# A change to a kernel

A Trainium2 kernel in raw Bass for eight cores. Each change is traced through the code before it is run; then its result is given, and at the end why.

## The inputs

From the reference program:

~~~python
D_MODEL = 1024
BATCH = 1
SEQ = 512
DEPTH = 2
CHUNK = 64
EPS = 1e-6
N_A_LAYERS = DEPTH // 2
N_B_LAYERS = DEPTH - N_A_LAYERS
SSM_EXPAND = 2
D_INNER = SSM_EXPAND * D_MODEL
SSM_HEAD_DIM = 64
N_SSM_HEADS = D_INNER // SSM_HEAD_DIM
N_SSM_GROUPS = 8
HEADS_PER_GROUP = N_SSM_HEADS // N_SSM_GROUPS
D_STATE = 128
SSM_CONV = 4
D_CONV_CH = D_INNER + 2 * N_SSM_GROUPS * D_STATE
D_IN_PROJ = D_INNER + D_CONV_CH + N_SSM_HEADS
ATT_HEAD_DIM = 64
N_Q_HEADS = D_MODEL // ATT_HEAD_DIM
N_KV_HEADS = 4
Q_PER_KV = N_Q_HEADS // N_KV_HEADS
Q_DIM = N_Q_HEADS * ATT_HEAD_DIM
KV_DIM = N_KV_HEADS * ATT_HEAD_DIM
WINDOW = 128
WINDOW_CHUNKS = WINDOW // CHUNK
D_FF = 2816
FFN_CONV = 3
kernel_name = "yoco_mamba2_swa_sink_convffn"
~~~

The reference program's inputs, by name, type and shape, before any split over the cores:

~~~text
x: float32 [1, 512, 1024]
a_norm_pre: float32 [1, 1024]
a_in_proj: float32 [1, 1024, 6176]
a_conv_w: float32 [1, 4, 4096]
a_conv_b: float32 [1, 4096]
a_dt_bias: float32 [1, 32]
a_a_log: float32 [1, 32]
a_d_skip: float32 [1, 32]
a_gate_norm: float32 [1, 2048]
a_out_proj: float32 [1, 2048, 1024]
a_norm_post: float32 [1, 1024]
kv_norm: float32 [1024]
w_kv: float32 [1024, 512]
b_kv: float32 [512]
b_norm_pre: float32 [1, 1024]
w_q: float32 [1, 1024, 1024]
b_q: float32 [1, 1024]
sinks: float32 [1, 16]
w_o: float32 [1, 1024, 1024]
b_o: float32 [1, 1024]
b_norm_post: float32 [1, 1024]
f_norm_pre: float32 [2, 1024]
f_up: float32 [2, 1024, 5632]
f_conv_w: float32 [2, 3, 5632]
f_conv_b: float32 [2, 5632]
f_down: float32 [2, 2816, 1024]
f_norm_post: float32 [2, 1024]
~~~

## The kernel

This version passes the check below. Parts that the changes do not touch are left out, as marked.

~~~python
from contextlib import ExitStack
import numpy as np
import concourse.bass as bass
from concourse import mybir
from concourse.alu_op_type import AluOpType as ALU
F32, F32R = mybir.dt.float32, mybir.dt.float32r
ACT = mybir.ActivationFunctionType
AX_X = mybir.AxisListType.X
EXP_SET = "natural_log_exp_and_others"
P = 128
CORES = 8
DM, SEQ, EPS = 1024, 512, 1e-6
KT = DM // P
# ... lines 14 to 22 left out
HALVES = 4
DOWN_HALVES = 3
EARLY = 4
GATE0, GATES = 3, 17
OUT = CH
NQ = OUT + 2
PAD = P - NQ
NV = 3 * CH
NU = NV + 2
HALO = 4
NC_ = NU + HALO
W0, WC0, V0, Q0T = SEQ - NU, SEQ - NC_, SEQ - NV, SEQ - NQ
L2 = 3 * SC - W0
CS0 = 2 * SC - 1
NCS, CW = SEQ - CS0, W0 - CS0
OUT_K = DI // P
GROUP_SLABS = 6
N_IN = NG * GROUP_SLABS
OUT0 = N_IN
U0 = OUT0 + OUT_K
D0 = U0 + 2 * FT
KV0 = D0 + FT
Q_FIRST = 6
KS0 = KV0 + Q_FIRST
VS0 = KV0 + KT + 2
O0 = VS0 + 2
U1 = O0 + KT
D1 = U1 + 2 * FT
N_SLABS = D1 + FT
# ... lines 52 to 58 stand in the diff
HALF_BANKS = ((7, 4), (5, 6))
VALUE_BANKS = ((5, 6), (2, 3))
MIX_BANKS = (0, 1)
APART_BANKS = (0, 3)
QUERY_BANKS = (2, 5)
MORE0 = OUT0 + RING
FURTHER0 = KV0 + RING + MORE
PLACES, _order = [], list(range(RING))
for _n in range(N_SLABS):
    if _n == MORE0:
        _order = [RING + i for i in range(MORE)] + _order
    if _n == FURTHER0:
        _order = [RING + MORE + i for i in range(FURTHER)] + _order
    _place = _order.pop(0)
    _held = [m for m in range(_n) if PLACES[m][0] == _place]
    PLACES.append((_place, _held[-1] if _held else None, len(_held) + 1))
    _order.append(_place)
_cols, _n = {}, 0
for _name, _count in (("a_pre", KT), ("a_conv", 4 * 32), ("a_convb", 32), ("a_gate", OUT_K), ("a_post", KT),
                      ("kvn", KT), ("b_kv", 4), ("b_pre", KT), ("b_q", KT), ("b_o", KT), ("b_post", KT),
                      ("f_pre", 2 * KT), ("f_conv", 2 * 3 * 2 * FT), ("f_convb", 2 * 2 * FT), ("f_post", 2 * KT)):
    _cols[_name] = _n
    _n += _count
COL, N_COLS = _cols, _n
def split_order(n):
    return n // GROUP_SLABS * 3 + n % GROUP_SLABS if n < N_IN and n % GROUP_SLABS < 3 else None
def gate_split(n):
    p = (n - U0) // 2
    return p - GATE0 if U0 <= n < D0 and (n - U0) % 2 == 0 and GATE0 <= p < GATE0 + GATES else None
# ... lines 88 to 107 left out
def sp_program(k, sp):
    def slab(n):
        place, before, _ = PLACES[n]
        if before is not None and split_order(before) is not None:
            sp.wait_ge(*k.lo_ready(before))
        elif before is not None and gate_split(before) is not None:
            sp.wait_ge(k.dlo_done, gate_split(before) + 1)
        elif before is not None and D0 <= before < KV0:
            sp.wait_ge(k.dlo_done, GATES + before - D0 + 1)
        elif before is not None:
            sp.wait_ge(k.slab_used, before + 1)
        elif n == MORE0:
            sp.wait_ge(k.slab_used, N_IN)
        elif n == FURTHER0:
            sp.wait_ge(k.slab_used, KV0)
        sp.dma_start(k.raw[place], k.d_slabs[n * P:(n + 1) * P, :]).then_inc(k.raw_loaded[place], 16)
# ... lines 124 to 129 left out
    slab(0)
    x_tiles(1, 2)
    slab(1)
    x_tiles(3, 4)
    slab(2)
# ... lines 135 to 141 left out
    for n in range(3, U0):
        slab(n)
    sp.dma_start(k.nsink[:, :], k.d_sinks.to_broadcast([NQ, 16])).then_inc(k.late_loaded, 16)
    sp.dma_start(k.amask[:, :], k.d_amask).then_inc(k.late_loaded, 16)
    sp.dma_start(k.colmask[:, :], k.d_colmask.to_broadcast([P, NQ])).then_inc(k.late_loaded, 16)
    sp.dma_start(k.rows[:, :], k.d_rows.to_broadcast([OUT, DM])).then_inc(k.late_loaded, 16)
    for n in range(U0, N_SLABS):
        slab(n)
    for half in range(2):
        sp.wait_ge(k.final_done, half + 1)
        t = slice(half * 512, (half + 1) * 512)
        sp.dma_start(k.d_out[:, t], k.down[:, half, :]).then_inc(k.stored, 16)
    sp.wait_ge(k.stored, 32)
def pool_program(k, pool):
    pool.memset(k.ones[:, :], 1.0).then_inc(k.ones_set, 1)
    pool.wait_ge(k.ones_set, 1)
    pool.affine_select(out=k.ident[:, :], in_=k.ones[:, :], compare_op=ALU.is_equal, fill=0.0,
                       base=0, pattern=[[1, P]], channel_multiplier=-1).then_inc(k.consts_ready, 1)
    pool.affine_select(out=k.tri[:, :], in_=k.ones[:, :], compare_op=ALU.is_ge, fill=0.0,
                       base=0, pattern=[[1, P]], channel_multiplier=-1).then_inc(k.consts_ready, 1)
    def add_squares(t, width):
        for c in range(1, KT):
            pool.wait_ge(k.bsq_done, 16 * t + KT + c + 1)
            if c > 1:
                pool.wait_ge(k.bsq_added, t * (KT - 1) + c - 1)
            before = k.stream_sums[:, 0:width] if c > 1 else k.sqs[:, 0, 0:width]
            pool.tensor_tensor(k.stream_sums[:, 0:width], before, k.sqs[:, c, 0:width], ALU.add).then_inc(k.bsq_added, 1)
    pool.wait_ge(k.slab_used, U0)
    pool.memset(k.o2[:, :, NQ:P], 0.0).then_inc(k.padded, 1)
    pool.memset(k.hs1[:, :, NQ:P], 0.0).then_inc(k.padded, 1)
    add_squares(0, NU)
# ... lines 173 to 179 stand in the diff
def low_slab(k, eng, n):
    i = split_order(n)
    eng.wait_ge(k.hi_act, i + 1)
    eng.tensor_tensor(k.wlo[i % HALVES][:, :], k.raw[PLACES[n][0]], k.whi[i % HALVES][:, :], ALU.subtract).then_inc(k.lo_ready(n)[0], 1)
def pe_program(k, pe):
    ps = k.ps
    def parts(n, c, w=P):
        s = split_order(n) % HALVES
        return k.whi[s][:, c * w:(c + 1) * w], k.wlo[s][:, c * w:(c + 1) * w]
    def full(n, c, bank):
        wh, wl = parts(n, c)
        pe.matmul(ps[:, bank, :], wh, k.hs[:, c, 0, :], start=(c == 0), stop=False)
        pe.matmul(ps[:, bank, :], wh, k.hs[:, c, 1, :], start=False, stop=False)
        return pe.matmul(ps[:, bank, :], wl, k.hs[:, c, 0, :], start=False, stop=(c == KT - 1))
    def window(n, c, bank):
        if n < GROUP_SLABS and n % GROUP_SLABS == 3:
            pe.wait_ge(k.window_done, c + 1)
        src = k.hw[:, c, :] if n % GROUP_SLABS == 3 else k.hw[:, c, HALO:]
        return pe.matmul(ps[:, bank, 0:src.shape[1]], weights(n, c), src, start=(c == 0), stop=(c == KT - 1))
    def slab_ready(n):
        if split_order(n) is not None:
            pe.wait_ge(*k.lo_ready(n))
        else:
            place, _, held = PLACES[n]
            pe.wait_ge(k.raw_loaded[place], 16 * held)
    def weights(n, c, w=P):
        return k.raw[PLACES[n][0]][:, c * w:(c + 1) * w]
    def slab(n, bank, block, between=None):
        slab_ready(n)
        for c in range(KT):
            last = block(n, c, bank)
            if between and c == KT // 2 - 1:
                between()
        last.then_inc(k.slab_used, 1)
    def first_slabs(jobs, parts_done, base, also=None, skew=0, lead=0):
        for step in range(KT + lead + skew * (len(jobs) - 1)):
            if step < KT:
                pe.wait_ge(parts_done, base + step + 1)
            if also:
                also(step)
            for j, (n, bank, block) in enumerate(jobs):
                c = step - lead - skew * j
                if not 0 <= c < KT:
                    continue
                if c == 0:
                    slab_ready(n)
                last = block(n, c, bank)
                if c == KT - 1:
                    last.then_inc(k.slab_used, 1)
    pe.wait_ge(k.ones_set, 1)
    pe.wait_ge(k.consts_ready, 2)
    def keep_clock(n, bank=7, at=0):
        for _ in range(n):
            last = pe.matmul(ps[:, bank, at:at + P], k.ones[:, :], k.ones[:, :], start=True, stop=True)
# ... lines 234 to 279 left out
    def ssd_5(g):
        pe.wait_ge(k.gsq_added, g + 1)
        pe.matmul(ps[:, 3, 0:NU], k.ones[:, :], k.gsq[0][:, :], start=True, stop=True).then_inc(k.gate_sums_ready, 1)
# ... lines 283 to 290 left out
    def in_proj_group(G):
        g = G - 1
        for j in range(GROUP_SLABS if G < NG else 2):
            n = G * GROUP_SLABS - 2 + j
            if n < GROUP_SLABS:
                slab(n, FIRST_BANKS[n], window)
# ... lines 297 to 306 left out
            slab(n, j % 3, window if j in (0, 1, 5) else full, first_turns if late and j == 3 else None)
# ... lines 308 to 316 left out
    def with_first_slabs(step):
# ... lines 318 to 324 left out
        if step == 0:
            keep_clock(WARM[5])
        if step == KT - 1:
            last.then_inc(k.dt_ready, 1)
        if step == SUM_STEP:
            pe.wait_ge(k.sq_added, KT)
            pe.matmul(ps[:, 6, :], k.ones[:, :], k.acc[:, :], start=True, stop=True).then_inc(k.sums_ready, 1)
    keep_clock(WARM[0])
    first_slabs([(j, FIRST_BANKS[j], full) for j in range(3)], k.lo_part_done, 0, with_first_slabs, 2, 1)
    slab(3, FIRST_BANKS[3], window)
# ... lines 335 to 340 left out
    def slab_rows(n, src, width):
        slab_ready(n)
        for m in range(KT):
            last = pe.matmul(ps[:, m, 0:width], weights(n, m), src, start=False, stop=False)
        last.then_inc(k.slab_used, 1)
    def tail_rows(n, srcs, width):
        for j in range(2):
            slab_ready(n + j)
        for m in range(KT):
            for j in range(2):
                last = pe.matmul(ps[:, m, 0:width], weights(n + j, m), srcs[j], start=False, stop=(j == 1))
                if m == KT - 1 and j == 0:
                    last.then_inc(k.slab_used, 1)
            last.then_inc(k.mix_ready if m < KT - 1 else k.slab_used, 1)
    pe.wait_ge(k.xbc_scaled, 4 * NG)
    for kk in range(EARLY):
        slab_ready(OUT0 + kk)
        pe.wait_ge(k.yn_done, kk + 1)
        out_part(kk, 2)
    keep_clock(WARM[3], 4)
    ssd_2(NG - 1)
    pe.wait_ge(k.z_scaled, 2 * NG)
    for kk in range(EARLY):
        out_part(kk, 0, 1)
        if kk == EARLY - 2:
            ssd_3(NG - 1)
            ssd_4(NG - 1)
    pe.wait_ge(k.y_done, 2 * NG - 1)
    for kk in range(EARLY):
        out_part(kk, 5, 7)
    ssd_5(NG - 1)
    pe.wait_ge(k.y_done, 2 * NG)
    for kk in range(EARLY):
        out_part(kk, 4, 6)
    pe.wait_ge(k.gate_copied, NG)
    for kk in range(EARLY):
        out_part(kk, 3).then_inc(k.slab_used, 1)
    for kk in range(EARLY, OUT_K - 2):
        pe.wait_ge(k.yn_done, kk + 1)
        slab_rows(OUT0 + kk, k.yn[:, kk, :], NU)
# ... lines 381 to 388 stand in the diff
    post_squares(0, NU)
    keep_clock(WARM[1], 7, 256).then_inc(k.warmed, 1)
    up = lambda n, c, bank: pe.matmul(ps[:, bank, 0:NU], weights(n, c), k.hs0[:, c, :], start=(c == 0), stop=(c == KT - 1))
    first_slabs([(U0 + j, j, up) for j in range(4)], k.part_done, 0, lambda step: step == KT and pre_squares(0, NU), 1)
    def gate_halves(p, bank):
        s = gate_split(U0 + 2 * p)
        if s == 0:
            pe.wait_ge(k.h0s_done, 8)
        pe.wait_ge(k.dlo_done, s + 1)
        for c in range(KT):
            wh, wl = (w[s % DOWN_HALVES][:, c * P:(c + 1) * P] for w in (k.dhi, k.dlo))
            both, high = k.h0s[:, c, :, :].rearrange("p s t -> p (s t)"), k.h0s[:, c, 0, :]
            end = c == KT - 1
            if not end:
                pe.matmul(ps[:, bank, 0:2 * NU], wh, both, start=(c == 0), stop=False)
            pe.matmul(ps[:, bank, 0:NU], wl, high, start=False, stop=False)
            if end:
                pe.matmul(ps[:, bank, 0:2 * NU], wh, both, start=False, stop=True).then_inc(k.slab_used, 1)
    for p in range(2, FT):
        if p >= 3:
            pe.wait_ge(k.u_done, p - 2)
        bank = 2 * (p % 3)
        if gate_split(U0 + 2 * p) is None:
            slab(U0 + 2 * p, bank, up)
        else:
            gate_halves(p, bank)
        slab(U0 + 2 * p + 1, bank + 1, up)
    last_up = [2 * (p % 3) + v for p in range(FT - 3, FT) for v in range(2)]
    def down_block(kk, m, start, stop):
        wh, wl = (w[(GATES + kk) % DOWN_HALVES][:, m * P:(m + 1) * P] for w in (k.dhi, k.dlo))
        pe.matmul(ps[:, m, 0:2 * NV], wh, k.f0[:, kk, :, :].rearrange("p s t -> p (s t)"), start=start, stop=False)
        return pe.matmul(ps[:, m, 0:NV], wl, k.f0[:, kk, 0, :], start=False, stop=stop)
    for kk in range(FT - 2):
        pe.wait_ge(k.f_lo_done, kk + 1)
        pe.wait_ge(k.dlo_done, GATES + kk + 1)
        for m in range(KT) if kk else (6, 7, *last_up):
            if kk == 0 and m in last_up[::2]:
                pe.wait_ge(k.u_done, FT - 2 + last_up.index(m) // 2)
            last = down_block(kk, m, kk == 0, False)
        last.then_inc(k.slab_used, 1)
    pe.wait_ge(k.f_lo_done, FT)
    pe.wait_ge(k.dlo_done, GATES + FT)
    for m in range(KT):
        last = down_block(FT - 2, m, False, False)
        if m == KT - 1:
            last.then_inc(k.slab_used, 1)
        down_block(FT - 1, m, False, True).then_inc(k.mix_ready if m < KT - 1 else k.slab_used, 1)
    kv = lambda n, c, bank: pe.matmul(ps[:, bank, 0:NV], weights(n, c), k.hk[:, c, :], start=(c == 0), stop=(c == KT - 1))
    def query_slab(t):
        n = KV0 + t if t < Q_FIRST else KV0 + t + 2
        slab_ready(n)
        for c in range(KT):
            if t == 0:
                pe.wait_ge(k.q_part_done, c + 1)
            last = pe.matmul(ps[:, QUERY_BANKS[t // 4] + t % 4 // 2, t % 2 * 2 * NQ:(t % 2 + 1) * 2 * NQ], weights(n, c), k.apart[:, c, :],
                             start=(c == 0), stop=(c == KT - 1))
        last.then_inc(k.slab_used, 1)
    pe.wait_ge(k.down_added, QUERY_BANKS[0] + 2)
    pe.wait_ge(k.q_h_done, KT)
    query_slab(0)
# ... lines 449 to 456 stand in the diff
        pe.wait_ge(k.kv_done, kt + 1)
        if u == 1:
            pe.wait_ge(k.kv_scaled, 2)
        if u >= 2:
            pe.wait_ge(k.masked, u - 1)
        if u == 3:
            pe.wait_ge(k.vtok_done, 1)
        for t in range(4):
            last = pe.matmul(ps[0:NQ, SCORE_BANKS[u][t // 2], (t % 2) * NV:(t % 2 + 1) * NV], k.qz[:, kt * 4 + t, h, :], k.kp[:, kt, :],
                             start=True, stop=True)
        last.then_inc(k.scores_ready, 1)
    def v_tokens():
        pe.wait_ge(k.masked, 2)
        pe.wait_ge(k.kv_done, 4)
        for kt in range(2):
            pe.transpose(ps[:, 4, kt * P:(kt + 1) * P], k.vp[:, kt, 0:P], k.ident[:, :])
            last = pe.transpose(ps[0:CH, 4, (2 + kt) * P:(3 + kt) * P], k.vp[:, kt, P:NV], k.ident[:, :])
        last.then_inc(k.vtok_ready, 1)
    def values(u):
        kt, h = u // 2, u % 2
        a, b = VALUE_BANKS[u % 2]
        pe.wait_ge(k.probs_done, u + 1)
        if u == 0:
            pe.wait_ge(k.qz_done, 4)
        if u == 1:
            pe.wait_ge(k.kv_scaled, 4)
        if u >= 2:
            pe.wait_ge(k.pta_done, u - 1)
            pe.wait_ge(k.ptb_done[0], u - 1)
        for t in range(4):
            c = slice(t * NQ, (t + 1) * NQ)
            pe.transpose(ps[:, a, c], k.probs[u][:, t, 0:P], k.ident[0:NQ, 0:NQ])
            last = pe.transpose(ps[0:CH, b, c], k.probs[u][:, t, P:NV], k.ident[0:NQ, 0:NQ])
        last.then_inc(k.pt_ready, 1)
    def mix_values(u):
        kt, h = u // 2, u % 2
        pe.wait_ge(k.pta_done, u + 1)
        pe.wait_ge(k.ptb_done[kt], h + 1)
        if h == 0:
            pe.wait_ge(k.masked, 3 + kt)
        r = slice(64 * h, 64 * h + 64)
        pe.matmul(ps[r, MIX_BANKS[kt], 0:4 * NQ], k.vtok[:, kt, r], k.pta[u % 2][:, :, :], start=True, stop=False)
        pe.matmul(ps[r, MIX_BANKS[kt], 0:4 * NQ], k.vtok[0:CH, 2 + kt, r], k.ptb[u % 2][:, :, :], start=False, stop=True).then_inc(k.o_ready, 1)
    def o_ready(kt):
        pe.wait_ge(k.o_done, kt + 1)
        if kt == 0:
            pe.wait_ge(k.masked, 4)
            pe.wait_ge(k.padded, 2)
        for j in range(4):
            slab_ready(O0 + 4 * kt + j)
    def o_columns(kt, *ms):
        for m in ms:
            for j in range(4):
                kk = 4 * kt + j
                last = pe.matmul(ps[:, HALF_BANKS[kt][m // 4], (m % 4) * P:(m % 4 + 1) * P], weights(O0 + kk, m), k.o2[:, kk, :],
                                 start=(j == 0), stop=(j == 3))
                if m == KT - 1:
                    last.then_inc(k.slab_used, 1)
# ... lines 515 to 524 stand in the diff
    v_tokens()
    values(0)
    values(1)
    scores(3)
    mix_values(0)
    mix_values(1)
    keep_clock(WARM[4], 3)
    o_ready(0)
    o_columns(0, 0, 1, 2, 3, 4, 5)
    values(2)
    values(3)
    o_columns(0, 6)
    mix_values(2)
    mix_values(3)
    o_columns(0, 7)
    o_ready(1)
    o_columns(1, *range(KT))
    def sum_squares(done, half, bank):
        pe.wait_ge(done, half + 1)
        for c in range(4 * half, 4 * half + 4):
            last = pe.matmul(ps[:, bank, 0:NQ], k.ones[:, :], k.sqs[:, c, 0:NQ], start=(c == 0), stop=(c == KT - 1))
        if half:
            last.then_inc(k.sq1_summed, 1)
    def up1_apart(i, cs):
        n = U1 + i
        slab_ready(n)
        for c in cs:
            if c % 4 == 0:
                pe.wait_ge(k.apart_done, c // 4 + 1)
            last = pe.matmul(ps[:, APART_BANKS[i % 2], i // 2 * 2 * NQ:(i // 2 + 1) * 2 * NQ], weights(n, c), k.apart[:, c, :],
                             start=(c == 0), stop=(c == KT - 1))
        if c == KT - 1:
            last.then_inc(k.slab_used, 1)
# ... lines 558 to 568 left out
    for ct in range(1, CT1):
        if ct >= 3:
            pe.wait_ge(k.u1_done, ct - 2)
        for i in range(4):
# ... lines 573 to 576 left out
            last.then_inc(k.slab_used, 1)
    def down_pair(p, ct):
        for e in range(2):
            last = pe.matmul(ps[OUT * e:OUT * e + OUT, 4 + ct, :], k.f1[:, 2 * p + e, :], weights(D1 + 2 * p + e, ct, 512),
                             start=(p == 0), stop=(p == FT // 2 - 1))
            if ct:
                last.then_inc(k.slab_used, 1)
# ... lines 584 to 603 left out
def act_program(k, act):
    ps = k.ps
    own = Steps(act, k.act_own)
    def high(G, j):
        n, i = G * GROUP_SLABS + j, 3 * G + j
        if i >= HALVES:
            act.wait_ge(k.slab_used, (i - HALVES) // 3 * GROUP_SLABS + (i - HALVES) % 3 + 1)
        place, _, held = PLACES[n]
        act.wait_ge(k.raw_loaded[place], 16 * held)
        act.activation(k.whi[i % HALVES][:, :], k.raw[place], ACT.Copy).then_inc(k.hi_act, 1)
# ... lines 614 to 624 left out
    for c in range(KT):
        act.wait_ge(k.x_loaded[c], 16)
        act.activation(k.hs[:, c, 0, :], k.h[:, c, :], ACT.Copy, scale=col(k, "a_pre", c)).then_inc(k.hi_part_done, 1)
        if c == 0:
            act.wait_ge(k.wdt_loaded, 16)
            act.activation(k.wdt_hi[:, :], k.wdt[:, :], ACT.Copy).then_inc(k.wdt_hi_done, 1)
# ... lines 631 to 670 left out
    def conv_silu(G, i):
# ... lines 672 to 676 left out
        act.activation(dst, k.cacc[1][:, 0:NU] if i == 3 else k.cacc[i % 2][:, :], ACT.Silu).then_inc(k.xbc_done, 1)
# ... lines 678 to 699 left out
    def b_tokens(g):
# ... lines 701 to 703 left out
        act.activation(k.btok[:, :, :], ps[:, 7, 0:3 * SC].rearrange("p (c n) -> p c n", c=3), ACT.Copy).then_inc(k.btok_done, 1)
    def gate_copy(g):
# ... lines 706 to 708 left out
        act.activation(k.grstd[:, :], ps[:, 3, 0:NU], ACT.Copy).then_inc(k.gate_copied, 1)
# ... lines 710 to 718 left out
    def in_group(G):
# ... lines 720 to 726 left out
        for j in range(2):
            act.wait_ge(k.z_scaled, g * 2 + j + 1)
            act.activation(k.sz[:, j, :], k.sz[:, j, :], ACT.Silu).then_inc(k.z_done, 1)
# ... lines 730 to 769 left out
    high(1, 2)
    for G in range(1, NG + 1):
        in_group(G)
    y_squares(NG - 1)
    gate_copy(NG - 1)
    gate_rstd(NG - 1)
    def mix_squares(t, end, width):
        def square(m, src):
            act.activation(k.sqs[:, m, 0:width], src[:, m, 0:width], ACT.Square).then_inc(k.bsq_done, 1)
        def added_square(m):
            act.wait_ge(k.down_added, m + 1)
            square(m, k.mix)
        for m in range(KT):
            if m < KT - 1:
                act.wait_ge(k.mix_ready, (KT - 1) * t + m + 1)
            else:
                act.wait_ge(k.slab_used, end)
            if t == 0:
                square(m, ps)
                continue
            act.activation(k.mix[:, m, 0:width], ps[:, m, width:2 * width], ACT.Copy).then_inc(k.low_copied, 1)
            if m:
                added_square(m - 1)
        if t:
            added_square(KT - 1)
        act.wait_ge(k.sq_summed, 2 * t + 1)
        rsqrt(k.rpost[:, 0:width], ps[:, 0, SUMS_AT[t]:SUMS_AT[t] + width]).then_inc(k.rstd_done, 1)
    def next_parts(t, name, off, dst, h0, width):
        for c in range(KT):
# ... lines 799 to 804 stand in the diff
    next_parts(0, "f_pre", 0, k.hs0, W0, NU)
    def high_half(i, n):
        place, _, held = PLACES[n]
        act.wait_ge(k.raw_loaded[place], 16 * held)
        act.activation(k.dhi[i % DOWN_HALVES][:, :], k.raw[place], ACT.Copy).then_inc(k.dhi_done, 1)
    def gate_high(p):
        if p - GATE0 >= DOWN_HALVES:
            act.wait_ge(k.slab_used, U0 + 2 * (p - DOWN_HALVES) + 1)
        high_half(p - GATE0, U0 + 2 * p)
    def down_high(kk):
        if kk >= DOWN_HALVES:
            act.wait_ge(k.slab_used, D0 + kk - DOWN_HALVES + 1)
# ... lines 817 to 832 stand in the diff
        for v in range(2):
# ... lines 834 to 845 stand in the diff
    for kk in range(DOWN_HALVES, FT):
        down_high(kk)
        if kk < DOWN_HALVES + KT:
            c = kk - DOWN_HALVES
            act.activation(k.apart[:, c, 0:NQ], k.h[:, c, Q0T:SEQ], ACT.Copy, scale=col(k, "b_pre", c)).then_inc(k.q_h_done, 1)
    act.preload_act_table_set(EXP_SET)
    mix_squares(1, KV0, NV)
    next_parts(1, "kvn", 0, k.hk, V0, NV)
    def kv_bias(i):
        act.wait_ge(k.kv_scaled, i + 1)
        dst = (k.kp if i < 2 else k.vp)[:, i % 2, :]
        act.activation(dst, k.kvs[i % 2][:, :], ACT.Identity, bias=col(k, "b_kv", i)).then_inc(k.kv_done, 1)
    def v_tokens():
        act.wait_ge(k.vtok_ready, 1)
        act.activation(k.vtok[:, 0:2, :], ps[:, 4, 0:2 * P].rearrange("p (k d) -> p k d", k=2), ACT.Copy)
        act.activation(k.vtok[0:CH, 2:4, :], ps[0:CH, 4, 2 * P:4 * P].rearrange("p (k d) -> p k d", k=2), ACT.Copy).then_inc(k.vtok_done, 1)
    def exp_scores(u):
        act.wait_ge(k.nmax_done, u + 1)
        for i in range(4):
            act.activation(k.probs[u][:, i, :], k.probs[u][:, i, :], ACT.Exp, bias=k.nmax[u][:, i:i + 1],
                           scale=CH ** -0.5, accum_out=k.psum_[u][:, i:i + 1])
        act.activation(k.esink[u][:, :], k.dsink[u][:, :], ACT.Exp).then_inc(k.exp_done, 1)
    def probs_by_keys(u):
        act.wait_ge(k.pt_ready, u + 1)
        if u < 2:
            act.activation(k.ptb[u][:, :, :].rearrange("p i q -> p (i q)"), ps[0:CH, VALUE_BANKS[u][1], 0:4 * NQ], ACT.Copy).then_inc(k.ptb_done[0], 1)
        if u >= 2:
            act.wait_ge(k.o_ready, u - 1)
        act.activation(k.pta[u % 2][:, :, :].rearrange("p i q -> p (i q)"), ps[:, VALUE_BANKS[u % 2][0], 0:4 * NQ], ACT.Copy).then_inc(k.pta_done, 1)
    def o_copy(kt):
        act.wait_ge(k.o_ready, 2 * kt + 2)
        act.activation(k.o2[:, kt * 4:kt * 4 + 4, 0:NQ], ps[:, MIX_BANKS[kt], 0:4 * NQ].rearrange("p (i q) -> p i q", i=4), ACT.Copy).then_inc(k.o_done, 1)
# ... lines 878 to 892 left out
    for half in range(2):
        act.wait_ge(k.mixt_done, half + 1)
        act.activation(k.sqs[:, 4 * half:4 * half + 4, 0:NQ], k.mixt[:, 4 * half:4 * half + 4, :], ACT.Square).then_inc(k.osq_done, 1)
    act.wait_ge(k.sq1_summed, 1)
    rsqrt(k.rpost1[:, :], ps[:, 7, 0:NQ]).then_inc(k.rcol_done, 1)
    for half in range(2):
        act.wait_ge(k.h1_done, half + 1)
        act.activation(k.sqs[:, 4 * half:4 * half + 4, 0:NQ], k.h1[:, 4 * half:4 * half + 4, :], ACT.Square).then_inc(k.h1sq_done, 1)
    act.wait_ge(k.sq1_summed, 2)
    rsqrt(k.rpre1[:, :], ps[:, 4, 0:NQ]).then_inc(k.rcol_done, 1)
    for ct in range(CT1):
# ... lines 904 to 913 left out
        act.activation(k.cv1[q][:, 0:2, :], k.cv1[q][:, 0:2, :], ACT.Silu).then_inc(k.f1silu_done, 1)
    act.preload_act_table_set(EXP_SET)
    def low_half(half):
        if half == 0:
            act.wait_ge(k.down_ready, 1)
        else:
            act.wait_ge(k.slab_used, N_SLABS)
        act.activation(k.lowd[:, half, :], ps[OUT:2 * OUT, 4 + half, :], ACT.Copy).then_inc(k.lowd_done, 1)
# ... lines 922 to 930 left out
def dve_program(k, dve):
    ps = k.ps
# ... lines 933 to 942 left out
    for c in range(KT):
        dve.wait_ge(k.hi_part_done, c + 1)
        dve.scalar_tensor_tensor(out=k.hs[:, c, 1, :], in0=k.h[:, c, :], scalar=col(k, "a_pre", c), in1=k.hs[:, c, 0, :],
                                 op0=ALU.mult, op1=ALU.subtract).then_inc(k.lo_part_done, 1)
        if c == 0:
            dve.wait_ge(k.wdt_hi_done, 1)
            dve.tensor_tensor(k.wdt_lo[:, :], k.wdt[:, :], k.wdt_hi[:, :], ALU.subtract).then_inc(k.wdt_lo_done, 1)
# ... lines 950 to 962 left out
    def scale_xbc(G, i):
        dve.wait_ge(k.slab_used, G * GROUP_SLABS + i + 1)
# ... lines 965 to 987 left out
    def scale_z(g, j):
        dve.wait_ge(k.slab_used, g * GROUP_SLABS + GROUP_SLABS - 1 + j)
# ... lines 990 to 996 left out
    def dt_steps():
# ... lines 998 to 1006 left out
        own.link(dve.tensor_tensor(k.dte[:, :], k.dte[:, :], k.dta[:, :], ALU.subtract))
    def decay_steps():
# ... lines 1009 to 1014 left out
        dve.tensor_tensor_scan(out=k.cs[:, :], data0=k.ones[:, :], data1=k.dta[:, :], initial=0.0,
# ... lines 1016 to 1123 left out
            scale_xbc(G, 3)
            low(G + 1, 2)
            conv(G, 3)
    dve.wait_ge(k.small_loaded, 16 * 4)
    scale_xbc(0, 0)
    dt_steps()
    scale_xbc(0, 1)
    decay_steps()
    conv(0, 1)
    dt_columns()
    scale_xbc(0, 2)
    scale_xbc(0, 3)
    conv(0, 2)
    conv(0, 3)
    for G in range(1, NG + 1):
        in_group(G)
    add_gate_squares(NG - 1)
    norm_y(NG - 1)
    def boundary(t, w_post, off, h0, width):
        dve.wait_ge(k.rstd_done, 2 + 2 * t)
        def scaled(c):
            if c == KT - 1 and t == 0:
                dve.wait_ge(k.warmed, 1)
            src = k.mix[:, c, 0:width] if t else ps[:, c, 0:width]
            own.done(dve.scalar_tensor_tensor(out=k.mix[:, c, 0:width], in0=src, scalar=col(k, w_post, off + c),
                                              in1=k.rpost[:, 0:width], op0=ALU.mult, op1=ALU.mult))
        scaled(0)
        for c in range(KT):
            own.wait()
# ... lines 1153 to 1165 stand in the diff
        dve.wait_ge(k.fsilu_done, p + 1)
        dve.wait_ge(k.fconv_done, 2 * p + 2)
        dve.tensor_tensor(k.cv[q][:, 0, :], k.cv[q][:, 0, :], k.cv[q][:, 1, :], ALU.mult).then_inc(k.f_prod_done, 1)
    def f_low(p):
        dve.wait_ge(k.f_hi_done, p + 1)
        dve.tensor_tensor(k.f0[:, p, 1, :], k.cv[p % 2][:, 0, :], k.f0[:, p, 0, :], ALU.subtract).then_inc(k.f_lo_done, 1)
    def low_half(i, n):
        dve.wait_ge(k.dhi_done, i + 1)
        dve.tensor_tensor(k.dlo[i % DOWN_HALVES][:, :], k.raw[PLACES[n][0]], k.dhi[i % DOWN_HALVES][:, :],
                          ALU.subtract).then_inc(k.dlo_done, 1)
    def down_low(kk):
        low_half(GATES + kk, D0 + kk)
    for p in range(FT):
        q, b = p % 2, 2 * (p % 3)
        if gate_split(U0 + 2 * p) is None:
            dve.wait_ge(k.slab_used, U0 + 2 * p + 2)
            dve.tensor_tensor(k.u[q][:, :, :], ps[:, b:b + 2, 0:NU], mid(k.rpre[:, 0:NU], 2), ALU.mult).then_inc(k.u_done, 1)
        else:
            dve.wait_ge(k.ulow_done, gate_split(U0 + 2 * p) + 1)
            own.link(dve.tensor_tensor(k.ulow[q][:, :], ps[:, b, 0:NU], k.ulow[q][:, :], ALU.add))
            dve.tensor_tensor(k.u[q][:, 0, :], k.ulow[q][:, :], k.rpre[:, 0:NU], ALU.mult)
            dve.wait_ge(k.slab_used, U0 + 2 * p + 2)
            dve.tensor_tensor(k.u[q][:, 1, :], ps[:, b + 1, 0:NU], k.rpre[:, 0:NU], ALU.mult).then_inc(k.u_done, 1)
        if p:
            f_product(p - 1)
        if gate_split(U0 + 2 * (p + 2)) is not None:
            low_half(p + 2 - GATE0, U0 + 2 * (p + 2))
        dve.wait_ge(k.u_done, p + 1)
        for s in (1, 2):
            for v in range(2):
                if s == 1:
                    dve.wait_ge(k.ftap0_done, 2 * p + v + 1)
                else:
                    dve.wait_ge(k.dve_own, own.n - 1 + v)
                w = col(k, "f_conv", (2 - s) * 2 * FT + p + v * FT)
                ins = dve.scalar_tensor_tensor(out=k.cv[q][:, v, :], in0=k.u[q][:, v, 2 - s:NU - s], scalar=w, in1=k.cv[q][:, v, :],
                                               op0=ALU.mult, op1=ALU.add)
                if s == 1:
                    own.done(ins)
                else:
# ... lines 1206 to 1215 stand in the diff
    f_low(FT - 1)
    for kk in range(DOWN_HALVES, FT):
        down_low(kk)
    dve.wait_ge(k.late_loaded, 16 * 4)
    own.link(dve.tensor_scalar(k.nsink[:, :], k.nsink[:, :], -1.0, None, ALU.mult))
    own.link(dve.tensor_tensor(k.wq[:, :], k.par[:, COL["f_post"]:COL["f_post"] + KT], k.par[:, COL["b_pre"]:COL["b_pre"] + KT], ALU.mult))
    dve.memset(k.qz[:, :, :, :], 0.0).then_inc(k.qz_zeroed, 1)
    for m in range(KT):
        dve.wait_ge(k.low_copied, m + 1)
        dve.tensor_tensor(k.mix[:, m, 0:NV], ps[:, m, 0:NV], k.mix[:, m, 0:NV], ALU.add).then_inc(k.down_added, 1)
        dve.wait_ge(k.down_added, m + 1)
        dve.tensor_scalar(k.apart[:, m, NQ:2 * NQ], k.mix[:, m, NV - NQ:NV], k.wq[:, m:m + 1], None, ALU.mult).then_inc(k.q_part_done, 1)
    boundary(1, "f_post", 0, V0, NV)
    dve.wait_ge(k.rstd_done, 5)
    def kv_scale(i):
        if i < 2:
            dve.wait_ge(k.slab_used, KS0 + i + 1)
        else:
            dve.wait_ge(k.slab_used, VS0 + i - 1)
            dve.wait_ge(k.kv_done, i - 1)
        dve.tensor_tensor(k.kvs[i % 2][:, :], ps[:, (0, 1, 2, 3)[i], 0:NV], k.rpre[:, 0:NV], ALU.mult).then_inc(k.kv_scaled, 1)
    def queries(kt):
        dve.wait_ge(k.slab_used, KV0 + (4, KT + 2)[kt])
        if kt:
            dve.wait_ge(k.qz_done, 2)
        bank = QUERY_BANKS[kt]
        src = ps[:, bank:bank + 2, 0:4 * NQ].rearrange("p b (i q) -> p b i q", i=2)
        for dst, at, r in ((k.qs, 0, k.rpre[:, NV - NQ:NV]), (k.qs2, NQ, k.rqboth[:, :])):
            for j in range(2):
                own.done(dve.tensor_tensor(dst[:, 2 * j:2 * j + 2, :], src[:, j, :, at:at + NQ], mid(r, 2), ALU.mult))
        own.wait()
        own.link(dve.tensor_tensor(k.qs[:, :, :], k.qs[:, :, :], k.qs2[:, :, :], ALU.add))
        b = k.par[:, COL["b_q"] + 4 * kt:COL["b_q"] + 4 * kt + 4].rearrange("p (i o) -> p i o", o=1)
        for h in range(2):
            r = slice(64 * h, 64 * h + 64)
            dve.tensor_tensor(k.qz[r, 4 * kt:4 * kt + 4, h, :], k.qs[r, :, :], b[r, :, :].to_broadcast([64, 4, NQ]), ALU.add).then_inc(k.qz_done, 1)
    def masked_max(u):
        dve.wait_ge(k.scores_ready, u + 1)
        kt, h = u // 2, u % 2
        for i, bank in enumerate(SCORE_BANKS[u]):
            own.done(dve.tensor_tensor(k.probs[u][:, 2 * i:2 * i + 2, :], ps[0:NQ, bank, 0:2 * NV].rearrange("p (i t) -> p i t", i=2),
                                       mid(k.amask[:, :], 2), ALU.add))
        own.wait()
        dve.tensor_reduce(out=k.rmax[u][:, :], in_=k.probs[u][:, :, :], axis=AX_X, op=ALU.max).then_inc(k.masked, 1)
        dve.wait_ge(k.masked, u + 1)
        sink = k.nsink[:, kt * 8 + h * 4:kt * 8 + h * 4 + 4]
        own.link(dve.scalar_tensor_tensor(out=k.nmax[u][:, :], in0=k.rmax[u][:, :], scalar=-(CH ** -0.5), in1=sink, op0=ALU.mult, op1=ALU.min))
        dve.tensor_tensor(k.dsink[u][:, :], k.nmax[u][:, :], sink, ALU.subtract).then_inc(k.nmax_done, 1)
    def normalise(u):
        dve.wait_ge(k.exp_done, u + 1)
        own.link(dve.tensor_tensor(k.den[u][:, :], k.psum_[u][:, :], k.esink[u][:, :], ALU.add))
        own.link(dve.reciprocal(k.den[u][:, :], k.den[u][:, :]))
        w = k.den[u][:, :].rearrange("p (i o) -> p i o", o=1).to_broadcast([NQ, 4, NV])
        dve.tensor_tensor(k.probs[u][:, :, :], k.probs[u][:, :, :], w, ALU.mult).then_inc(k.probs_done, 1)
    def probs_by_keys(u):
        dve.wait_ge(k.pt_ready, u + 1)
        dve.wait_ge(k.o_ready, u - 1)
        dve.tensor_copy(k.ptb[u % 2][:, :, :].rearrange("p i q -> p (i q)"), ps[0:CH, VALUE_BANKS[u % 2][1], 0:4 * NQ]).then_inc(k.ptb_done[1], 1)
    def by_tile(name, off, half):
        i = COL[name] + off + 4 * half
# ... lines 1276 to 1291 stand in the diff
    normalise(3)
    probs_by_keys(2)
    probs_by_keys(3)
    halves = [slice(0, 4), slice(4, 8)]
    def o_half(kt, half):
        return ps[:, HALF_BANKS[kt][half], :].rearrange("p (i q) -> p i q", i=4)[:, :, 0:NQ]
    own.done(dve.tensor_tensor(k.bf[:, :], k.par[:, COL["b_post"]:COL["b_post"] + KT], k.par[:, COL["f_pre"] + KT:COL["f_pre"] + 2 * KT], ALU.mult))
    for half, t in enumerate(halves):
        own.done(dve.tensor_tensor(k.apart[:, t, 0:NQ], k.h[:, t, Q0T:SEQ], by_tile("f_pre", KT, half), ALU.mult))
    dve.wait_ge(k.slab_used, O0 + 4)
    for half, t in enumerate(halves):
        own.done(dve.tensor_tensor(k.mixa[:, t, :], o_half(0, half), by_tile("b_o", 0, half), ALU.add))
    own.wait()
    for half, t in enumerate(halves):
        if half == 0:
            dve.wait_ge(k.half_ready, 1)
        else:
            dve.wait_ge(k.slab_used, U1)
        dve.tensor_tensor(k.mixt[:, t, :], o_half(1, half), k.mixa[:, t, :], ALU.add).then_inc(k.mixt_done, 1)
        dve.wait_ge(k.mixt_done, half + 1)
        bf = k.bf[:, 4 * half:4 * half + 4].rearrange("p (i o) -> p i o", o=1).to_broadcast([P, 4, NQ])
        dve.tensor_tensor(k.apart[:, t, NQ:2 * NQ], k.mixt[:, t, :], bf, ALU.mult).then_inc(k.apart_done, 1)
    for half, t in enumerate(halves):
        own.done(dve.tensor_tensor(k.mixw[:, t, :], k.mixt[:, t, :], by_tile("b_post", 0, half), ALU.mult))
    dve.wait_ge(k.rcol_done, 1)
    own.wait()
    def weigh(t):
        own.done(dve.tensor_tensor(k.mixw[:, t, :], k.mixw[:, t, :], mid(k.rpost1[:, :], 4), ALU.mult))
    weigh(halves[0])
# ... lines 1321 to 1337 left out
    for ct in range(CT1):
        q = ct % 2
        dve.wait_ge(k.slab_used, U1 + 4 * ct + 4)
# ... lines 1341 to 1379 left out
def trunk(nc, d_x, d_slabs, d_wdt, d_par, d_hpar, d_dskip, d_sinks, d_rows, d_dtmask, d_amask, d_colmask, d_out):
# ... lines 1381 to 1385 left out
    with ExitStack() as ctx:
# ... lines 1387 to 1393 left out
        k.ones, k.ident, k.tri = (sb(ctx, x, [P, P]) for x in ("ones", "ident", "tri"))
# ... lines 1395 to 1397 left out
        k.stream_sums, k.post_sums = k.sq
        with ExitStack() as st:
# ... lines 1400 to 1432 left out
            k.sqs, k.mix = sb(st, "sqs", [P, KT, NU]), sb(st, "mix", [P, KT, NU])
# ... lines 1434 to 1437 left out
            with ExitStack() as s2:
                k.hs0 = sb(s2, "hs0", [P, KT, NU])
# ... lines 1440 to 1442 left out
                k.u, k.cv = two(s2, "u", [P, 2, NU]), two(s2, "cv", [P, 2, NV])
                k.h0s, k.ulow = sb(s2, "h0s", [P, KT, 2, NU], F32R), two(s2, "ulow", [P, NU])
# ... lines 1445 to 1464 left out
        k.ps = ctx.enter_context(nc.psum_tensor("ps", [P, 8, 512], F32))
# ... lines 1466 to 1469 left out
        k.hi_act, k.scales_loaded, k.lo_dve, k.window_done, k.slab_used, k.act_own, k.dve_own = sems(
            "hi_act", "scales_loaded", "lo_dve", "window_done", "slab_used", "act_own", "dve_own")
# ... lines 1472 to 1487 left out
        k.mix_ready, k.bsq_done, k.bsq_added, k.sq_summed, k.h_done, k.part_done, k.warmed, k.padded = sems(
            "mix_ready", "bsq_done", "bsq_added", "sq_summed", "h_done", "part_done", "warmed", "padded")
        k.u_done, k.ftap0_done, k.fconv_done, k.fsilu_done, k.f_prod_done = sems(
            "u_done", "ftap0_done", "fconv_done", "fsilu_done", "f_prod_done")
        k.h0s_done, k.ulow_done = sems("h0s_done", "ulow_done")
        k.f_hi_done, k.f_lo_done, k.dhi_done, k.dlo_done, k.low_copied, k.down_added = sems(
            "f_hi_done", "f_lo_done", "dhi_done", "dlo_done", "low_copied", "down_added")
        k.q_h_done, k.q_part_done, k.post_added, k.kv_scaled, k.kv_done, k.vtok_ready, k.vtok_done, k.qz_zeroed, k.qz_done = sems(
            "q_h_done", "q_part_done", "post_added", "kv_scaled", "kv_done", "vtok_ready", "vtok_done", "qz_zeroed", "qz_done")
# ... lines 1497 to 1566 left out
    for core in range(CORES):
# ... lines 1568 to 1587 left out
~~~

## The check

Each version is built for the chip and then run in the instruction-level simulator with its race detector on. The run must end, and the outputs must be finite and agree with the reference within bounds. A version can fail by a data race, a semaphore race, a deadlock, NaN or inf, wrong values, a read of memory that it has not written, or a refusal by the build. The simulator fills memory that was never written with NaN and refuses most reads of bytes that still belong to an earlier tile.

## Change 1, to the kernel above

~~~diff
--- before.py
+++ after.py
@@ -52,7 +52,7 @@
 CT1 = 2 * DFF // 512
 SUM_STEP = 8
 FIRST_BANKS = (2, 0, 1, 7, 4, 5)
-WARM = (9, 10, 4, 8, 2, 10)
+WARM = (9, 6, 4, 8, 2, 10)
 LATE = 4
 SUMS_AT = (256, 0)
 SCORE_BANKS = ((7, 0), (1, 4), (7, 0), (1, 4))
@@ -173,7 +173,7 @@
     for m in range(1, KT):
         pool.wait_ge(k.bsq_done, 16 + m + 1)
         if m > 1:
-            pool.wait_ge(k.post_added, KT - 1 + m - 1)
+            pool.wait_ge(k.post_added, KT - 2 + m - 1)
         before = k.post_sums[:, 0:NV] if m > 1 else k.sqs[:, 0, 0:NV]
         pool.tensor_tensor(k.post_sums[:, 0:NV], before, k.sqs[:, m, 0:NV], ALU.add).then_inc(k.post_added, 1)
     add_squares(1, NV)
@@ -381,8 +381,12 @@
     pe.wait_ge(k.yn_done, OUT_K)
     tail_rows(OUT0 + OUT_K - 2, [k.yn[:, OUT_K - 2 + j, :] for j in range(2)], NU)
     def post_squares(t, width):
-        pe.wait_ge(k.post_added, (t + 1) * (KT - 1))
-        pe.matmul(ps[:, 0, SUMS_AT[t]:SUMS_AT[t] + width], k.ones[:, :], k.post_sums[:, 0:width], start=True, stop=True).then_inc(k.sq_summed, 1)
+        pe.wait_ge(k.post_added, KT - 2 + t * (KT - 1))
+        last = pe.matmul(ps[:, 0, SUMS_AT[t]:SUMS_AT[t] + width], k.ones[:, :], k.post_sums[:, 0:width], start=True, stop=(t == 1))
+        if t == 0:
+            pe.wait_ge(k.bsq_done, KT)
+            last = pe.matmul(ps[:, 0, SUMS_AT[t]:SUMS_AT[t] + width], k.ones[:, :], k.sqs[:, KT - 1, 0:width], start=False, stop=True)
+        last.then_inc(k.sq_summed, 1)
     def pre_squares(t, width):
         pe.wait_ge(k.bsq_added, t * (KT - 1) + KT - 1)
         pe.matmul(ps[:, 7, 0:width], k.ones[:, :], k.stream_sums[:, 0:width], start=True, stop=True).then_inc(k.sq_summed, 1)
@@ -449,8 +453,10 @@
     post_squares(1, NV)
     for t in range(1, Q_FIRST):
         query_slab(t)
-    first_slabs([(KS0, 0, kv), (KS0 + 1, 1, kv)], k.part_done, KT, None, 1)
+    pe.wait_ge(k.part_done, 2 * KT)
+    slab(KS0, 0, kv)
     pre_squares(1, NV)
+    slab(KS0 + 1, 1, kv)
     def scores(u):
         kt, h = u // 2, u % 2
         pe.wait_ge(k.qz_done, u + 1)
@@ -515,10 +521,9 @@
             if kt and m == 3:
                 last.then_inc(k.half_ready, 1)
     query_slab(6)
+    query_slab(7)
     scores(0)
     scores(1)
-    query_slab(7)
-    pe.wait_ge(k.qz_done, 2)
     for i in range(2):
         slab(VS0 + i, 2 + i, kv)
     scores(2)
@@ -799,6 +804,9 @@
             act.wait_ge(k.h_done, KT * t + c + 1)
             act.activation(dst[:, c, :], k.h[:, c, h0:SEQ], ACT.Copy, scale=col(k, name, off + c)).then_inc(k.part_done, 1)
             act.activation(k.sqs[:, c, 0:width], k.h[:, c, h0:SEQ], ACT.Square).then_inc(k.bsq_done, 1)
+        if t == 0:
+            for c in range(0, KT, 2):
+                act.activation(k.h0s[:, c:c + 2, 0, :], k.hs0[:, c:c + 2, :], ACT.Copy).then_inc(k.h0s_done, 1)
         act.wait_ge(k.sq_summed, 2 * t + 2)
         rsqrt(k.rpre[:, 0:width], ps[:, 7, 0:width]).then_inc(k.rstd_done, 1)
     mix_squares(0, U0, NU)
@@ -817,16 +825,14 @@
         else:
             act.wait_ge(k.slab_used, U0 + 2 * (GATE0 + GATES + kk - DOWN_HALVES) + 1)
         high_half(GATES + kk, D0 + kk)
-    for c in range(0, KT, 2):
-        act.activation(k.h0s[:, c:c + 2, 0, :], k.hs0[:, c:c + 2, :], ACT.Copy).then_inc(k.h0s_done, 1)
+    def gate_low_copy(p):
+        act.wait_ge(k.slab_used, U0 + 2 * p + 1)
+        act.activation(k.ulow[p % 2][:, :], ps[:, 2 * (p % 3), NU:2 * NU], ACT.Copy).then_inc(k.ulow_done, 1)
     def f_high(p):
         act.wait_ge(k.f_prod_done, p + 1)
         act.activation(k.f0[:, p, 0, :], k.cv[p % 2][:, 0, :], ACT.Copy).then_inc(k.f_hi_done, 1)
     for p in range(FT):
         q = p % 2
-        if gate_split(U0 + 2 * p) is not None:
-            act.wait_ge(k.slab_used, U0 + 2 * p + 1)
-            act.activation(k.ulow[q][:, :], ps[:, 2 * (p % 3), NU:2 * NU], ACT.Copy).then_inc(k.ulow_done, 1)
         act.wait_ge(k.u_done, p + 1)
         if p >= 2:
             act.wait_ge(k.f_lo_done, p - 1)
@@ -834,12 +840,14 @@
             tile = p + v * FT
             act.activation(k.cv[q][:, v, :], k.u[q][:, v, 2:NU], ACT.Identity, bias=col(k, "f_convb", tile),
                            scale=col(k, "f_conv", 2 * 2 * FT + tile)).then_inc(k.ftap0_done, 1)
-        act.wait_ge(k.fconv_done, 2 * p + 1)
-        act.activation(k.cv[q][:, 0, :], k.cv[q][:, 0, :], ACT.Silu).then_inc(k.fsilu_done, 1)
         if p:
             f_high(p - 1)
         if gate_split(U0 + 2 * (p + 3)) is not None:
             gate_high(p + 3)
+        if gate_split(U0 + 2 * (p + 1)) is not None:
+            gate_low_copy(p + 1)
+        act.wait_ge(k.fconv_done, 2 * p + 1)
+        act.activation(k.cv[q][:, 0, :], k.cv[q][:, 0, :], ACT.Silu).then_inc(k.fsilu_done, 1)
         if FT - 2 - DOWN_HALVES < p < FT - 1:
             down_high(p - FT + 1 + DOWN_HALVES)
     f_high(FT - 1)
@@ -1153,13 +1161,16 @@
             dve.tensor_tensor(k.h[:, c, h0:SEQ], k.h[:, c, h0:SEQ], k.mix[:, c, 0:width], ALU.add).then_inc(k.h_done, 1)
             if c + 1 < KT:
                 scaled(c + 1)
-    for m in range(1, KT):
+    for m in range(1, KT - 1):
         dve.wait_ge(k.bsq_done, m + 1)
         if m > 1:
             dve.wait_ge(k.post_added, m - 1)
         before = k.post_sums[:, 0:NU] if m > 1 else k.sqs[:, 0, 0:NU]
         dve.tensor_tensor(k.post_sums[:, 0:NU], before, k.sqs[:, m, 0:NU], ALU.add).then_inc(k.post_added, 1)
     boundary(0, "a_post", 0, W0, NU)
+    dve.wait_ge(k.h0s_done, KT // 2)
+    for c in range(0, KT, 2):
+        dve.tensor_tensor(k.h0s[:, c:c + 2, 1, :], k.hs0[:, c:c + 2, :], k.h0s[:, c:c + 2, 0, :], ALU.subtract).then_inc(k.h0s_done, 1)
     dve.wait_ge(k.rstd_done, 3)
     def f_product(p):
         q = p % 2
@@ -1206,10 +1217,6 @@
                     ins.then_inc(k.fconv_done, 1)
         if p:
             f_low(p - 1)
-        else:
-            dve.wait_ge(k.h0s_done, KT // 2)
-            for c in range(0, KT, 2):
-                dve.tensor_tensor(k.h0s[:, c:c + 2, 1, :], k.hs0[:, c:c + 2, :], k.h0s[:, c:c + 2, 0, :], ALU.subtract).then_inc(k.h0s_done, 1)
         if FT - 2 - DOWN_HALVES < p < FT - 1:
             down_low(p - FT + 1 + DOWN_HALVES)
     f_product(FT - 1)
@@ -1276,16 +1283,16 @@
         return k.par[:, i:i + 4].rearrange("p (i o) -> p i o", o=1).to_broadcast([P, 4, NQ])
     dve.wait_ge(k.qz_zeroed, 1)
     own.link(dve.tensor_tensor(k.rqboth[:, :], k.rpost[:, NV - NQ:NV], k.rpre[:, NV - NQ:NV], ALU.mult))
+    kv_scale(0)
     queries(0)
-    kv_scale(0)
     kv_scale(1)
+    queries(1)
     masked_max(0)
     masked_max(1)
-    queries(1)
+    kv_scale(2)
     normalise(0)
-    kv_scale(2)
+    kv_scale(3)
     normalise(1)
-    kv_scale(3)
     masked_max(2)
     masked_max(3)
     normalise(2)
~~~

### Trace

1. Hunks in order.
- `WARM[1]`: 10 to 6 warm-up matmuls, bank 7.
- Pool: the `post_added` wait base becomes KT-2.
- `post_squares`: waits for 6 + 7t. For t=0 a second matmul on `sqs[:, 7]` accumulates in bank 0 after `bsq_done` 8.
- PE: KS0 goes to bank 0 by `slab` after `part_done` 16, then `pre_squares(1)`, then KS0+1 to bank 1.
- PE: `query_slab(7)` moves ahead of the scores, and the `qz_done` 2 wait is removed.
- ACT: the `h0s` high copies move into `next_parts(0)`, before the `sq_summed` wait.
- ACT pair loop: the `ulow` copy runs one pair ahead, and Silu comes after it.
- DVE: six post adds instead of seven. The `h0s` low subtracts move to just after `boundary(0)`.
- DVE attention order: kv0, q0, kv1, q1, max0, max1, kv2, n0, kv3, n1.

2. Do the `post_added` counts close? DVE `range(1, KT - 1)` gives m=1..6, six increments. Pool m=2 waits 6+1=7, and m=7 waits 12. Pool adds seven, reaching 13, and PE t=1 waits 6+7=13. The counts agree.

3. Can the new second matmul read `sqs[:, 7]` too early, or can ACT overwrite it? `pe.wait_ge(k.bsq_done, KT)` covers the eighth Square. ACT does not rewrite `sqs` in `next_parts` until `act.wait_ge(k.sq_summed, 2 * t + 1)`, and that increment is on the second matmul. The first has start=True and the second start=False, with columns 256 to 449 of bank 0 (NU=194). The first clears bank 0's bits only, and the bank's sums are already finished. ACT may be squaring bank 7 meanwhile, a different bank. The warm-up writes to bank 7 follow the `bsq_done` 8 wait, and DVE reads that bank after `warmed`. This is closed, and fewer warm-up matmuls leave no data behind that anyone reads.

4. The moved `h0s` copies. The new ACT stream for t=0 is:
- c=0..7: `wait h_done c+1`; write `hs0[:, c, :]`, inc `part_done`; Square from `h` into `sqs`, inc `bsq_done`.
- then `act.activation(k.h0s[:, c:c + 2, 0, :], k.hs0[:, c:c + 2, :], ACT.Copy)` for c=0,2,4,6.

Who writes `hs0`? ACT does, in the same stream. Which wait orders those writes before the copies' reads? The former place stood after `act.wait_ge(k.sq_summed, 2)`. That passed through PE `pre_squares` (`bsq_added` 7) and Pool (`bsq_done` 16), so it implied that ACT's last Square, and the strict-FIFO instructions before it, had completed. The move drops this chain.

5. Does some remaining wait replace it? The last wait ahead of the copies is `h_done` 8. DVE increments it in `boundary(0)` from `rstd_done`, its own semaphore and `warmed`. `warmed` comes from PE after `post_squares(0)`, which depends only on the mix squares. None of these depends on `part_done` or on `bsq_done` above 8. The `hs0` writes for c=0..7 therefore have no completion edge to the copies. The c=6 copy reads `hs0[:, 7, :]`, whose writer is only a Square and three copies ahead of it.

6. Could the ACT queue itself order this? In the Trainium skill's VectorE page, the gap between instructions is not a data-visibility fence, and a same-engine read-after-write without a semaphore was measured stale. A ScalarE accumulator output used by the next op was stale too, and the compiler treats such an edge as needing a semaphore. That page also says one intervening DVE op removed the staleness in its measurement, so stale values at this distance are not certain. The access is nonetheless unordered by any semaphore. The surrounding code takes the strict view: DVE waits on its own `u_done`, `down_added`, `mixt_done` and `masked` before reading its own output, and uses `own.n - 1 + v` for exact distances; ACT has `Steps(act, k.act_own)`. No such wait was added here. This is a finding: an unordered read-after-write on `hs0`.

7. DVE subtract and PE reader. DVE waits `h0s_done` 4, ACT's four copies, and adds four. PE waits 8 at s=0. ACT's copies need nothing from that subtract, so no cycle appears. What earlier tensors share `h0s` bytes stands in omitted allocation lines, so that part stays open.

8. The `ulow` lookahead. At ACT p=2 the copy takes pair 3 after `slab_used` U0+7. PE pair 3 needs `u_done` 1, `h0s_done` 8 and `dlo_done` 1. DVE supplies the last at p=1 from `gate_high(3)`, issued at ACT p=0. At middle p=10 the copy of pair 11 needs `dlo_done` 9, from DVE p=9 and ACT p=8. The last is p=18, pair 19, for 17 copies in all. Slot reuse: copy p+1 overwrites the `ulow` of pair p-1 after `u_done` p+1, so the old reader is finished. Banks: ACT reads 2((p+1)%3), and DVE reads that bank only after `ulow_done`. Silu of pair p waits for PE pair p+1, which needs only `u_done` p-1 and earlier low halves. No cycle.

9. Key slabs. `part_done` reaches 8+8=16. KS0 raises `slab_used` to KS0+1, `kv_scale(0)` reads bank 0 while PE writes 7 and 1, and `pre_squares(1)` waits on Pool's 14 additions, which need nothing from KS0.

10. The removed `qz_done` 2 wait. VS slabs write banks 2 and 3, which `queries(0)` reads. `scores(1)` stands before them and has `pe.wait_ge(k.qz_done, u + 1)` = 2, so the cover remains. `queries(1)` needs KV0+10, reached by `query_slab(7)`, which now precedes every score. Banks 5 and 6 are protected until `qz_done` 4 in `values(0)`.

11. The DVE order. `kv_scale(2)` waits VS0+1 and `kv_done` 1, and `kv_scale(3)` waits VS0+2 and `kv_done` 2. PE produces both slabs after `scores(1)`, without needing `normalise`. ACT's interleaving is omitted, but moving these producers earlier takes nothing from it. `scores(2)` and `scores(3)` keep their `masked` waits for banks 7, 0, 1 and 4.

12. Weighing: counts, banks and slots close. One fault remains, ACT reading its own `hs0` output with no completion wait, present on every schedule because no semaphore path exists. Values could still come out right, but a race detector that requires same-engine ordering should stop there first. The expected failure is a data race on `hs0` at the first moved copy.

Verdict before the run: it fails with a data race (chance of passing: 17 in 100).

### Result

The version failed with a data race.

~~~text
RaceCondition: Single-core race (core 0)
READ(hs0) without proper synchronization with prior op WRITE(hs0) which is Activation instruction #304, but this READ is only synchronized with Activation instructions through #303.
Prior Instruction I-4388 : ACT Activation wait:S[h_done]>=1 out=[dt.float32@hs0_set:[[1552, 128], [1, 194]]] in=[dt.float32@h_set+318:[[4096, 128], [1, 194]], 0, dt.float32@par_set+236:[[620, 128], [1, 1]], 0] func=ActivationFunctionType.Copy  update:S[part_done]++1
Current Instruction I-4411 : ACT Activation out=[dt.float32r@h0s_set:[[3104, 128], [388, 2], [1, 194]]] in=[dt.float32@hs0_set:[[1552, 128], [1, 388]], 0, 1, 0] func=ActivationFunctionType.Copy  update:S[h0s_done]++1
~~~

## Trying a fix

Step 5 found this: I-4388 is the c=0 write of `hs0` (ACT #304, raising `part_done` to 1), and I-4411 is the first moved `h0s` copy, ordered only through #303. The copies need ACT to wait for `part_done` 8.

~~~diff
--- before.py
+++ after.py
@@ -806,4 +806,5 @@
             act.activation(k.sqs[:, c, 0:width], k.h[:, c, h0:SEQ], ACT.Square).then_inc(k.bsq_done, 1)
         if t == 0:
+            act.wait_ge(k.part_done, KT)
             for c in range(0, KT, 2):
                 act.activation(k.h0s[:, c:c + 2, 0, :], k.hs0[:, c:c + 2, :], ACT.Copy).then_inc(k.h0s_done, 1)
~~~

The eighth `part_done` comes from the c=7 write, so all `hs0` writes are complete before the first copy, and the DVE subtracts inherit that order through `h0s_done` 4. All eight increments precede the wait on ACT, so no cycle arises; the t=1 increments come later. The remaining risk is a second fault behind this one, in the bytes `h0s` takes over or in the left-out ACT attention order. Passing is likely. Chance of passing: 86 in 100.

The patched version passed the check.

The pass confirms that `part_done` 8 orders all four `h0s` copies after the `hs0` writes; the patched version was not run on a chip. It cures the fault and keeps every hunk of the change. The c=0 copy now also waits for the writes of tiles 2 to 7, which it does not read. A wait for `part_done` c + 2 inside the loop is another place to mend. The hunks were only tested together.

## Why change 1 failed

A same-engine read-after-write on ScalarE or VectorE needs a wait on completion or an explicit drain. The rule rests on the message and on the Trainium skill's VectorE page. Before the change, `sq_summed` 2 stood ahead of the copies: it needs `bsq_added` 7, which needs `bsq_done` 16, ACT's last Square. Harm on a chip is unclear: that page measured no staleness with one intervening DVE op, and here even tile 7's write has a Square and three copies before its reader.

The trace in hindsight. The forecast was right, and steps 4 to 6 decided it by following the lost `sq_summed` chain and finding no other edge back to ACT. The message names the first moved copy, as expected.

Step 9 is false in "reads bank 0 while PE writes 7 and 1". DVE passes `dve.wait_ge(k.rstd_done, 5)` first, which follows `pre_squares(1)`, and `scores(0)` needs `qz_done` 1, raised after `kv_scale(0)`. Bank 7 is therefore not being written then; bank 1 can be.

The recounted `post_added`, `bsq_done`, `ulow` and `slab_used` values hold. The patched version keeps all the other hunks, so the doubt left open in step 7 about bytes under `h0s` brings no fault in the checker. Step 11 left ACT's omitted interleaving open; it too passed.

To carry over. When a block is moved ahead of a wait on its own engine, list the buffers it reads that the same engine wrote, and check that a wait still standing before it proves those writes complete; a wait fed by another engine counts only if its chain includes the completion of those writes or of a later instruction in that engine's FIFO, as the chain through ACT's last Square did here.
